# A change to a kernel

A Trainium2 kernel in raw Bass. Each change is traced through the code before it is run; then its result is given, and at the end why.

## The inputs

From the reference program:

~~~python
D_MODEL = 1024
BATCH = 1
SEQ = 256
DEPTH = 2
GRID_W = 64
CTX_LEN = 256
N_SUB = 3
D_FF = 2816
NA_HEADS = 8
NA_HEAD_DIM = 64
NA_KH = 8
NA_KW = 16
ML_HEADS = 4
ML_HEAD_DIM = 128
ML_CHUNK = 128
ROPE_THETA = 10000.0
SG_CHUNK = 128
SG_WIDTH = 2048
SG_GROUPS = 8
NA_WIDTH = NA_HEADS * NA_HEAD_DIM
ML_WIDTH = ML_HEADS * ML_HEAD_DIM
MIX_WIDTH = NA_WIDTH + ML_WIDTH
N_GATES = 4 * ML_HEADS
P_EVEN = 3 * NA_WIDTH + 4 * ML_WIDTH + N_GATES
SPLITS = (NA_WIDTH, 2 * NA_WIDTH, 3 * NA_WIDTH, 3 * NA_WIDTH + ML_WIDTH, 3 * NA_WIDTH + 2 * ML_WIDTH,
          3 * NA_WIDTH + 3 * ML_WIDTH, 3 * NA_WIDTH + 4 * ML_WIDTH)
N_EVEN = (DEPTH + 1) // 2
N_ODD = DEPTH // 2
EPS = 1e-6
HEAD_DIM = 64
BLOCK = 128
A_HEADS = 8
A_KV_HEADS = 2
WINDOW = 128
B_HEADS = 8
FOX_BIAS_INIT = 3.0
C_HEADS = 8
IDX_HEADS = 4
IDX_DIM = 64
DSA_TOPK_MAX = 256
D_HEADS = 8
MLA_Q_RANK = 256
MLA_KV_RANK = 128
MLA_NOPE = 64
MLA_ROPE = 32
MLA_V = 64
N_EXPERTS = 16
N_GROUPS = 4
TOPK_GROUPS = 1
def setup_inputs(seed=0):
    out = dict(first_inputs(seed))
    for name, value in second_inputs(seed + 1).items():
        if name != "x":
            out[name + "_2"] = value
    return out
def setup_inputs(seed=0):
    import zlib
    import numpy as np
    out = dict(_drawn_inputs(seed))
    spreads = {}
    factors = {'na_rpb': 8.0,
     'ml_head_g': 4.599,
     'sg_ln_g': 4.643,
     'sg_ln_b': 8.0,
     'even_b_f_2': 64.0,
     'even_sinks_2': 5.742,
     'odd_q_norm_2': 8.0,
     'odd_kv_norm_2': 8.0}
    for name, (base, spread) in spreads.items():
        noise = np.random.default_rng([zlib.crc32(name.encode()), seed]).standard_normal(out[name].shape)
        drawn = base * np.exp(spread * noise) if base else spread * noise
        out[name] = jnp.asarray(drawn.astype(out[name].dtype))
    for name, factor in factors.items():
        out[name] = (out[name] * factor).astype(out[name].dtype)
    return out
~~~

## The kernel

This version passes the check below. Parts that the changes do not touch are left out, as marked.

~~~python
from contextlib import ExitStack, nullcontext
import numpy as np
import concourse.bass as bass
from concourse import mybir
F32 = mybir.dt.float32
F32R = mybir.dt.float32r
I32 = mybir.dt.int32
ALU = mybir.AluOpType
ACT = mybir.ActivationFunctionType
AX = mybir.AxisListType
P = 128
D = 1024
KC = 8
T = 256
# ... lines 15 to 20 left out
NM = 3
# ... lines 22 to 30 left out
    def mark(self, *key):
        self.at[key] = self.count
# ... lines 33 to 35 left out
    def then_inc(self, sem, n):
        return self
# ... lines 38 to 52 left out
    def wait_ge(self, signal, *key):
        n = signal.count if not key else signal.at.get(key, 0) if self.counting else signal.at[key]
        if self.heard.get(signal, 0) < n:
            self.heard[signal] = n
            self.e.wait_ge(signal.sem, n)
def bc(ap, n):
    return ap.unsqueeze(1).to_broadcast([P, n, ap.shape[-1]])
SELECTION_STEPS = 14
W1 = T + 2
HALF = T + 2
# ... lines 63 to 66 left out
        first, self.block = self.block, min(self.block + n, 18 * KC)
# ... lines 68 to 74 left out
def program(nc, dram):
# ... lines 76 to 78 left out
    def sb(where, name, shape, dt=F32):
        return where.enter_context(nc.sbuf_tensor(name, shape, dt))
    result = signal("s_result")
    act_out = signal("s_act_out")
    dve_out = signal("s_dve_out")
# ... lines 84 to 92 left out
    banks = [ctx.enter_context(nc.psum_tensor(f"bank{i}", [P, 512], F32)) for i in range(8)]
    bank_of = {}
# ... lines 95 to 97 left out
    X = sb(ctx, "X", [P, KC, 2 * T])
    hh = sb(ctx, "hh", [P, KC, HALF + W1], F32R)
    hl = sb(ctx, "hl", [P, KC, HALF + W1], F32R)
# ... lines 101 to 109 left out
    def const(where, name, shape, view=None):
# ... lines 111 to 115 left out
    ident = const(ctx, "ident", [P, P])
# ... lines 117 to 139 left out
        a.st = sb(where, f"st_{name}", [P, 4, units])
# ... lines 141 to 144 left out
        Y = sb(mx, "Y", [P, 2, D])
# ... lines 146 to 199 left out
        sg.st = sb(ph, "sst", [P, 2, 8])
    ffn_room(4, 1, 1, T, [(1, 2)])
    ev = Room()
    with ExitStack() as mx:
        ev.Y = sb(mx, "Y2", [P, 2, D])
        ev.qa = sb(mx, "e_qa", [P, 4, T])
        ev.ka = sb(mx, "e_ka", [P, T])
        ev.vA = sb(mx, "e_va", [P, 2, P])
        ev.qb = sb(mx, "e_qb", [P, 4, T])
        ev.kb = sb(mx, "e_kb", [P, 4, T])
        ev.vB = sb(mx, "e_vb", [P, 2, 512])
        ev.swm = const(mx, "swdist", [P, 2, T])
        ev.cam = const(mx, "causal", [P, 2, T])
        ev.snk = const(mx, "sinks", [P, 8], dram["sinks"].partition_broadcast(P))
        ev.bf = const(mx, "bf", [8, 1])
        ev.s8 = const(mx, "sel8", [8, 8, P])
        ev.fr = sb(mx, "e_fr", [8, 3, T])
        ev.on8 = sb(mx, "e_on8", [8, T])
        ev.cc = sb(mx, "e_cc", [P, 2, 8])
        ev.rt = sb(mx, "e_rt", [P, 2])
        ev.a = attention_room(mx, "ev", T, 32)
# ... lines 221 to 249 left out
    od = Room()
    with ExitStack() as mx:
        od.Y = sb(mx, "Y3", [P, 2, D])
        od.qc = sb(mx, "o_qc", [P, 4, T])
        od.kc = sb(mx, "o_kc", [P, T])
        od.qi = sb(mx, "o_qi", [P, 2, T])
# ... lines 256 to 262 stand in the diff
        od.ch = sb(mx, "o_ch", [P, 3, T], F32R)
        od.cl = sb(mx, "o_cl", [P, 3, T], F32R)
        od.qng = const(mx, "oqn", [P, 3])
        od.dist = const(mx, "dist", [P, 2, T])
        od.cam = const(mx, "causal2", [P, 2, T], dram["causal"])
        od.ocs = const(mx, "ocs", [P, 2, T])
        od.osw = const(mx, "oswap", [P, P])
        od.sc = sb(mx, "o_sc", [P, 2, T])
        od.wk = sb(mx, "o_wk", [P, 2, T])
        od.rl = sb(mx, "o_rl", [P, 2, T])
        od.eq = sb(mx, "o_eq", [P, T])
        od.cu = sb(mx, "o_cu", [P, T])
        od.m8 = sb(mx, "o_m8", [P, 8])
        od.cn = sb(mx, "o_cn", [P, 2])
        od.on = sb(mx, "o_on", [P, T])
# ... lines 278 to 284 stand in the diff
    seqs = [[2, 3, 0, 1], [3, 2, 1, 0]]
    pairs = [(step, d, h) for step in range(2) for d in range(2) for h in range(4)]
# ... lines 287 to 289 left out
    NA = [("na", qb, h) for pair in range(4) for qb in range(2) for h in (2 * pair, 2 * pair + 1)]
    EV = units_of(["sw"]) + [("fo", qb, h) for half in range(2) for qb in range(2) for h in range(4 * half, 4 * half + 4)]
    OD = units_of(["la", "ds"])
# ... lines 293 to 296 left out
    def half_rows(h):
        return slice(64 * (h % 2), 64 * (h % 2) + 64)
# ... lines 299 to 306 left out
    def tensor_program(e):
        w = Lane(e)
        order.clear()
        st = Room()
        st.tile, st.turn, st.kept, st.drain, st.host, st.units = 0, 0, set(), {}, False, iter(())
        mods = ModSums()
        def mm(out, lhsT, rhs, start, stop):
            return e.matmul(out, lhsT, rhs, start=start, stop=stop, skip_group_check=True)
        def claim(b, key, by, *drained):
            if b in st.drain:
                w.wait_ge(*st.drain[b])
            st.drain[b] = (by, *drained)
            bank_of[key] = b
            return banks[b]
        def bank(key, by, *drained):
            while st.turn % 8 in st.kept:
                st.turn += 1
            st.turn += 1
            return claim((st.turn - 1) % 8, key, by, *drained)
# ... lines 326 to 338 left out
        def pad():
            n = -st.tile % TILES
            if n:
# ... lines 342 to 347 stand in the diff
                if slab is not None:
                    result.mark("slab", slab)
            elif slab is not None:
                ins.then_inc(*result("slab", slab))
        def wmm(name, out, xh, xl, first, last, *key):
            h, l, slab = tiles([name])
            mm(out, h, xh, first, False)
            mm(out, h, xl, False, False)
            ended(mm(out, l, xh, False, last), slab, last, key)
# ... lines 357 to 418 left out
        def ffn(u, nm):
            f = ffns[u]
            l, j, n, nw = f.l, f.j, f.n, len(f.terms)
            for half, nf in enumerate(f.parts):
# ... lines 423 to 439 left out
                last = half == len(f.parts) - 1
# ... lines 441 to 453 left out
        def attention(name, units, a, logits, values, pv_banks):
            for u in range(len(units) + 4):
# ... lines 456 to 460 left out
                if 0 <= v < len(units):
# ... lines 462 to 466 left out
                    ins.then_inc(*result("turned", name, v))
                v = u - 4
                if 0 <= v:
# ... lines 470 to 476 left out
                    for k in range(nk):
                        ins = mm(b[:, o:o + 64], a.ET[:, v % 3, P * k:P * k + P], values(kd, h, k), k == 0, k == nk - 1)
                    ins.then_inc(*result("pv", name, v))
                yield
# ... lines 481 to 486 stand in the diff
                ins = e.transpose(b[:, P * q:P * q + P], y[:, q, P * c:P * c + P], ident[:])
            ins.then_inc(*result("turn", name, c))
        def project(name, chunks, c0, n, h, by, *key, m0=0, every=0):
# ... lines 490 to 504 left out
        def out_proj(name, part, nk, h, after):
            for d in range(KC):
                b = bank((name, d), dve_out, name, d)
                for k in range(nk):
                    w.wait_ge(dve_out, *h(k))
                    wmm((name, d, k), b[:, 0:T], *part(k), k == 0, k == nk - 1, name, d)
                after(d - 1)
            result.mark("h read", name)
            after(KC - 1)
# ... lines 514 to 518 left out
        def h_part(k):
# ... lines 520 to 523 left out
        def sum_of(i, k, *x):
            w.wait_ge(dve_out, *x)
            ins = mm(st.sums[:, 0:T], ones[:], X[:, k, 0:T], k == 0, k == KC - 1)
            if k == KC - 1:
                ins.then_inc(*result("sum", i))
# ... lines 529 to 531 left out
        def mixer0():
# ... lines 533 to 536 left out
            def logits(u, kd, qb, hd, b):
# ... lines 538 to 540 left out
            def values(kd, hd, k):
# ... lines 542 to 555 left out
            def rotate(name, src):
                for hp in range(2):
                    b = bank((name, hp), dve_out, name, hp)
                    w.wait_ge(dve_out, "mk", 3)
                    w.wait_ge(const_in["swap"], 0)
                    mm(b[:].rearrange("p (h t) -> p h t", h=2), ml.swap[:], src[:, 2 * hp:2 * hp + 2, 0:T],
                       True, True).then_inc(*result(name, hp))
# ... lines 563 to 629 left out
        def gating_mixer():
# ... lines 631 to 663 left out
            def part(d, half):
                o = T * (d % 2) if d < 6 else 0
                b = banks[bank_of["sgout", d]][:, o:o + T]
                for k in range(8 * half, 8 * half + 8):
                    w.wait_ge(dve_out, "z", k)
                    wmm(("sgout", d, k), b, zh[half][:, k % 8, :], zl[half][:, k % 8, :], k == 0 and (d > 5 or d % 2 == 0), k == 15,
                        "sgout", d)
# ... lines 671 to 683 left out
        def even_mixer():
            def h(k):
                return ("zl", 6, k)
            def logits(u, kd, qb, hd, b):
# ... lines 688 to 699 left out
            def values(kd, hd, k):
# ... lines 701 to 718 left out
            b = bank(("ecc",), dve_out, "ecc")
            w.wait_ge(dve_out, "cum")
            for q in range(2):
# ... lines 722 to 739 stand in the diff
                    turned(0, bank(("turn", "ev", 0), dve_out, "turn l", "ev", 0))
                attend(2)
                project("ein", 1, 10, T, h, dve_out, "ekb", m0=m)
                if m == 3:
                    turned(1, bank(("turn", "ev", 1), dve_out, "turn l", "ev", 1))
# ... lines 745 to 753 stand in the diff
                if d == 4:
                    turned(2, claim(3, ("turn", "ev", 2), dve_out, "turn l", "ev", 2))
# ... lines 756 to 759 left out
            ends = [claim(d - 6, ("wo0", d), dve_out, "wo0", d)[:, 0:T] for d in (6, 7)]
# ... lines 761 to 781 left out
        def selection():
            for qb in range(2):
                n = P * (qb + 1)
                for hd in range(4):
                    r = half_rows(hd)
                    b = bank(("idx", qb, hd), act_out, "idx", qb, hd)
                    w.wait_ge(act_out, "oqi", 1)
                    mm(b[:, 0:n], od.qi[r, hd // 2, P * qb:P * qb + P], od.ki[r, 0:n], True, True).then_inc(*result("idx", qb, hd))
                    yield
                for _ in range(SELECTION_STEPS):
                    yield
        def pump(n):
            for _ in range(n):
                next(st.selection, None)
# ... lines 796 to 826 stand in the diff
                w.wait_ge(by, *ready)
# ... lines 828 to 874 stand in the diff
            b = bank(("aff", l), act_out, "aff", l)
# ... lines 876 to 913 left out
            def group(g, n):
                S = n // P
                blocks = [(s_, slice(P * s_, P * s_ + P)) for s_ in range(S)]
                turn = [0]
# ... lines 918 to 1017 left out
        st.host = True
        ffn(1, 0)
        st.host = False
# ... lines 1021 to 1040 left out
    def scalar_program(e):
        w = Lane(e)
        st = Room()
        st.tile, st.split, st.selection, st.units = 0, 0, iter(()), iter(())
        def split_upto(n):
            while st.split < min(n, len(order)):
# ... lines 1047 to 1050 left out
                e.activation(wh[i % NB][:], raw[i % NR][:], ACT.Copy).then_inc(*slab_high(i))
                st.split += 1
        def taken(n):
            for i in range(-(-st.tile // TILES), -(-(st.tile + n) // TILES)):
                split_upto(i + NB)
# ... lines 1056 to 1061 stand in the diff
        def sqrt_table(*key):
            w.wait_ge(dve_out, "ones")
            act(warm[:], ones[:, 0:1], ACT.Sqrt, key=("warm", *key))
        def square(nm, n, k, *x):
# ... lines 1066 to 1072 left out
            e.activation((sq4 if n == T else sq)[:, k % deep, :], X[:, k, 0:n], ACT.Square).then_inc(*act_out("square", nm, k))
        def fold_shift(nm, *free):
            row, shift, _ = fold_terms[nm]
# ... lines 1076 to 1078 left out
            e.activation(hh[:, :, o:o + 2], mvec(row, shift).unsqueeze(2).to_broadcast([P, KC, 2]), ACT.Copy).then_inc(*act_out("shift", nm))
# ... lines 1080 to 1098 left out
        def norm(nm, terms, tmp, *h_free):
            if h_free:
                w.wait_ge(result, "h read", *h_free)
            for u in range(KC * len(terms)):
                wi, k = divmod(u, KC)
                row, shift, _ = terms[wi]
# ... lines 1105 to 1109 left out
        def ffn(u, nm):
            f = ffns[u]
            n = f.n
            for half, nf in enumerate(f.parts):
# ... lines 1114 to 1131 left out
                last = half == len(f.parts) - 1
# ... lines 1133 to 1145 left out
        def attention(name, units, a):
# ... lines 1147 to 1170 left out
        def attend(n):
            for _ in range(n):
                next(st.units, None)
        def turn_out(name, c, h_free):
            w.wait_ge(result, "turn", name, c)
            w.wait_ge(result, "h read", *h_free)
            e.activation(hh[:, c, 0:T], banks[bank_of["turn", name, c]][:, 0:T], ACT.Copy).then_inc(*act_out("turn h", name, c))
# ... lines 1178 to 1352 left out
        def even_mixer():
# ... lines 1354 to 1377 left out
            def turned(i):
                w.wait_ge(result, "turn", "ev", i)
                e.activation(hh[:, 2 * i:2 * i + 2, T:2 * T], banks[bank_of["turn", "ev", i]][:].rearrange("p (c t) -> p c t", c=2),
                             ACT.Copy).then_inc(*act_out("turn h", "ev", i))
# ... lines 1382 to 1398 left out
        def selection():
# ... lines 1400 to 1410 left out
        def pump(n):
            for _ in range(n):
                next(st.selection, None)
# ... lines 1414 to 1465 stand in the diff
            w.wait_ge(dve_out, *before)
            w.wait_ge(result, *before)
            e.activation(q.rows[:], banks[bank_of["aff", l]][0:16, 0:T], ACT.Sigmoid).then_inc(*act_out("aff", l))
            for s_ in range(2):
                for half in range(2):
                    w.wait_ge(result, "xt", l, s_, half)
                    e.activation(q.Xt[:, s_, 512 * half:512 * half + 512], banks[bank_of["xt", l, s_, half]][:],
                                 ACT.Copy).then_inc(*act_out("xt", l, s_, half))
            def group(g, n):
# ... lines 1475 to 1479 left out
                w.wait_ge(result, "h read", *(("moe", l, g - 1) if g else ("wo0", "wo1")[l:l + 1]))
                for d in range(KC):
                    w.wait_ge(result, "xe", l, g, d)
                    e.activation(hh[:, d, 0:n], banks[bank_of["xe", l, g, d]][:, 0:n], ACT.Copy).then_inc(*act_out("xe", l, g, d))
# ... lines 1484 to 1553 left out
    def vector_program(e):
        w = Lane(e)
        st = Room()
        st.tile, st.split, st.host, st.selection, st.units = 0, 0, False, iter(()), iter(())
        mods = ModSums()
        def split_upto(n):
            while st.split < min(n, len(order)):
                i = st.split
                w.wait_ge(slab_high, i)
                e.tensor_tensor(wl[i % NB][:], raw[i % NR][:], wh[i % NB][:].bitcast(F32), ALU.subtract).then_inc(*slab_low(i))
                st.split += 1
        def taken(n):
            for i in range(-(-st.tile // TILES), -(-(st.tile + n) // TILES)):
                if st.host and i:
                    mod_sums()
                    for n_ in mods.advance(4):
                        mod_block(n_)
                split_upto(i + NB)
# ... lines 1572 to 1577 stand in the diff
            g, k = divmod(n, KC)
            src = mring[:, n % NM, :]
            w.wait_ge(mod_in[n % NM], n)
            for who in range(both(g)):
                acc, c = macc[:, g % 2, who, :], cvec[:, k, who:who + 1]
                if k == 0:
                    w.wait_ge(result, "macc read", g - 2)
                    e.tensor_scalar(acc, src, c, None, ALU.mult).then_inc(*dve_out("block", n, who))
                else:
                    w.wait_ge(dve_out, "block", n - 1, who)
                    e.scalar_tensor_tensor(acc, src, c, acc, ALU.mult, ALU.add).then_inc(*dve_out("block", n, who))
# ... lines 1589 to 1631 left out
        def fold_begin(nm):
# ... lines 1633 to 1635 left out
            row, shift, scale = fold_terms[nm]
# ... lines 1637 to 1652 left out
        def norm(nm, g, terms, n, tmp):
# ... lines 1654 to 1661 left out
            for u in range(U + 1):
                if nm == 0 and u == 10:
                    split_upto(1)
                if u < U:
                    wi, k = divmod(u, KC)
# ... lines 1667 to 1673 left out
                if u:
                    wi, k = divmod(u - 1, KC)
# ... lines 1676 to 1748 left out
                    e.tensor_reduce(mx, b[:, 0:n], AX.X, ALU.max).then_inc(*dve_out("mx", name, u))
# ... lines 1750 to 1773 left out
        def attend(n):
            for _ in range(n):
                next(st.units, None)
        def heads_of(y, qb, c):
            return y[:, qb, c:c + 512].rearrange("p (q h d) -> p q h d", q=1, d=64), 1
        def turn_out(name, c):
            w.wait_ge(act_out, "turn h", name, c)
            e.tensor_tensor(hl[:, c, 0:T], banks[bank_of["turn", name, c]][:, 0:T], hh[:, c, 0:T].bitcast(F32),
                            ALU.subtract).then_inc(*dve_out("turn l", name, c))
        def residual(name, d, scale=None, o=0):
            b = banks[bank_of[name, d]][:, o:o + T]
            w.wait_ge(result, name, d)
            behind()
            if scale is None:
                e.scalar_tensor_tensor(X[:, d, 0:T], X[:, d, 0:T], ALPHA, b, ALU.mult, ALU.add).then_inc(*dve_out(name, d))
            else:
                e.scalar_tensor_tensor(X[:, d, 0:T], b, scale[:, d:d + 1], X[:, d, 0:T], ALU.mult,
                                       ALU.add).then_inc(*dve_out(name, d))
# ... lines 1792 to 1846 left out
                e.tensor_tensor(src[:, :, 0:T], src[:, :, 0:T], bc(ml.cs[:, 0, :], 4), ALU.mult).then_inc(*dve_out(name, "cos"))
                behind()
                e.tensor_tensor(src[:, :, 0:T], src[:, :, 0:T], ml.r1[:], ALU.add).then_inc(*dve_out(name, "done"))
# ... lines 1850 to 1898 left out
            def update(n, unit):
                step, d, h = unit
                x = 4 * d + h
                w.wait_ge(result, "outer", n)
                if n >= 16:
                    w.wait_ge(result, "num", n - 16)
                if n >= 8:
                    w.wait_ge(dve_out, "ct", n - 8)
                e.scalar_tensor_tensor(ml.CT[:, x, :], ml.CT[:, x, :], ml.APB[:, d, step, h:h + 1], banks[bank_of["outer", n]][:, 0:129],
                                       ALU.mult, ALU.add).then_inc(*dve_out("ct", n))
# ... lines 1909 to 1929 left out
                e.tensor_tensor(ml.SW[:, i % 3, :], ml.W[:, i % 3, :], b[:, 2 * P:3 * P], ALU.mult).then_inc(*dve_out("sw", i))
# ... lines 1931 to 2075 left out
        def even_mixer():
# ... lines 2077 to 2131 left out
            def turned(i):
                w.wait_ge(act_out, "turn h", "ev", i)
                e.tensor_tensor(hl[:, 2 * i:2 * i + 2, T:2 * T], banks[bank_of["turn", "ev", i]][:].rearrange("p (c t) -> p c t", c=2),
                                hh[:, 2 * i:2 * i + 2, T:2 * T].bitcast(F32), ALU.subtract).then_inc(*dve_out("turn l", "ev", i))
# ... lines 2136 to 2159 left out
        def selection():
# ... lines 2161 to 2163 left out
            for qb in range(2):
# ... lines 2165 to 2180 left out
                src = s
                for it in range(8):
                    behind()
                    e.max(od.m8[:], src).then_inc(*dve_out("top", qb, it))
                    if it < 7:
                        dst = od.wk[:, it % 2, 0:n]
                        behind()
                        e.match_replace(dst, od.m8[:], src, -3e38).then_inc(*dve_out("less", qb, it))
                        src = dst
# ... lines 2190 to 2204 left out
                e.scalar_tensor_tensor(eq, cu, od.cn[:, 1:2], eq, ALU.is_le, ALU.mult).then_inc(*dve_out("eq kept", qb))
# ... lines 2206 to 2215 left out
        def pump(n):
            for _ in range(n):
                next(st.selection, None)
# ... lines 2219 to 2307 stand in the diff
            one = q.gs[:, 1, :].rearrange("p (q g) -> p q g", q=2)
            def step(ins, *key):
# ... lines 2310 to 2324 left out
            src, dst, tmp = g4[0], g4[1], g4[2]
# ... lines 2326 to 2331 left out
            step(e.tensor_tensor(tmp, tmp, bc(q.first[:, 0:4], 2), ALU.mult), "order")
            behind()
            step(e.tensor_reduce(q.sm[:, 1, :], tmp, AX.X, ALU.max), "first")
# ... lines 2335 to 2440 left out
        st.host = True
        ffn(1, 0)
        st.host = False
# ... lines 2444 to 2464 left out
    def pool_program(e):
# ... lines 2466 to 2488 left out
        for u in range(16):
            if u >= 2:
                w.wait_ge(dve_out, "bias sum", u - 2)
            _, qb, h = NA[u]
# ... lines 2493 to 2502 left out
        for l, before in ((0, "even phase"), (1, "odd phase")):
# ... lines 2504 to 2538 left out
    dram["wstream"] = nc.dram_tensor("in_wstream", (len(order), P, SLAB), F32, kind="ExternalInput").ap()
# ... lines 2540 to 2546 left out
    def _(e):
        sync_program(e)
    @block.gpsimd
    def _(e):
        pool_program(e)
    @block.scalar
    def _(e):
        scalar_program(e)
    @block.vector
    def _(e):
        vector_program(e)
    @block.tensor
    def _(e):
# ... lines 2560 to 2563 left out
def shape_constants():
# ... lines 2565 to 2567 left out
    sw = np.zeros((P, P), f)
# ... lines 2569 to 2574 left out
    co, si = np.cos(ang).astype(f).T, np.sin(ang).astype(f).T
    cs = np.zeros((P, 2, T), f)
    cs[:, 0] = np.repeat(co, 2, 0)
    cs[0::2, 1] = -si
    cs[1::2, 1] = si
    c["mlcs"] = cs
# ... lines 2581 to 2596 stand in the diff
        for i in range(n):
# ... lines 2598 to 2612 left out
    st = np.clip(col - 8, 0, 48)
# ... lines 2614 to 2651 left out
def stream(a, order):
    def cols(w, parts):
        out = []
        for p in parts:
            out.append(np.zeros((w.shape[0], p), np.float32) if isinstance(p, int) else w[:, p[0]:p[1]])
        return np.concatenate(out, 1)
# ... lines 2658 to 2664 left out
    qa = [(64 * h, 64 * h + 64) for c in range(4) for h in (c, c + 4)]
# ... lines 2666 to 2678 stand in the diff
        if n in two or n == "sgin":
# ... lines 2680 to 2701 left out
def kernel(**inputs):
# ... lines 2703 to 2707 left out
    dram = {n: nc.dram_tensor("in_" + n, v.shape, F32, kind="ExternalInput").ap() for n, v in arrays.items()}
    dram["out"] = nc.dram_tensor("out_0", (P, KC, T), F32, kind="ExternalOutput").ap()
    order = program(nc, dram)
# ... lines 2711 to 2714 left out
~~~

## The check

Each version is built for the chip and then run in the instruction-level simulator with its race detector on. The run must end, and the outputs must be finite and agree with the reference within bounds. A version can fail by a data race, a semaphore race, a deadlock, NaN or inf, wrong values, a read of memory that it has not written, or a refusal by the build. The simulator fills memory that was never written with NaN and refuses most reads of bytes that still belong to an earlier tile. The race detector takes semaphore waits and drains, with what follows from them, as order. Queue order serves between TensorE's matmuls and transposes, except in the row-tile case below; on another engine it does not order a compute instruction's write after an earlier compute instruction's read, whatever the distance. It also counts as data races, when nothing orders them, two engines on one PSUM bank and 32-partition quadrant, reads included; two matmuls from different row tiles of one tiling mode into one bank and quadrant; and two Pool instructions in which different Q7 cores both read or both write the same 16 partitions, the cores being counted from each operand's start partition. A wait on an engine's compute instruction covers its earlier compute instructions. Most reads of SBUF or PSUM bytes last written under another tensor's name are refused, padding included.

## Change 1, to the kernel above

~~~diff
--- before.py
+++ after.py
@@ -256,7 +256,7 @@
         od.ki = sb(mx, "o_ki", [P, T])
         od.vw = sb(mx, "o_vw", [P, 2, P])
         od.wi = sb(mx, "o_wi", [P, 2, 4])
-        od.kf = sb(mx, "o_kf", [P, 8, T])
+        od.kn = sb(mx, "o_kn", [P, 4, T])
         od.vD = sb(mx, "o_vd", [P, 2, 512])
         od.kr = sb(mx, "o_kr", [P, T])
         od.cq = sb(mx, "o_cq", [P, 3, T])
@@ -278,7 +278,7 @@
         od.dd = sb(mx, "o_dd", [P, 2, T])
         od.rt = sb(mx, "o_rt", [P, 2, T])
         od.a = attention_room(mx, "od", T, 32)
-    od.qf = X[:, :, T:2 * T]
+    od.qn, od.qr = X[:, 0:4, T:2 * T], X[:, 4:6, T:2 * T]
     od.lsq = sq[:].rearrange("p a (b t) -> p (a b) t", b=2)
     moe_room(1)
     order = []
@@ -342,6 +342,10 @@
                 order[-1].extend([None] * n)
                 result.mark("slab", st.tile // TILES)
                 st.tile += n
+        def pad4():
+            n = -st.tile % 4
+            order[-1].extend([None] * n)
+            st.tile += n
         def ended(ins, slab, last, key):
             if last:
                 ins.then_inc(*result(*key))
@@ -481,6 +485,21 @@
         def attend(n):
             for _ in range(n):
                 next(st.units, None)
+        def turn_pair(name, y, i, b):
+            for c in range(2):
+                for q in range(2):
+                    ins = e.transpose(b[:, T * c + P * q:T * c + P * q + P], y[:, q, T * i + P * c:T * i + P * c + P], ident[:])
+            ins.then_inc(*result("turn", name, i))
+        def where(d):
+            return banks[5 + d // 2][:, T * (d % 2):T * (d % 2) + T]
+        def out_banks(out):
+            for d in range(0, 6, 2):
+                claim(5 + d // 2, (out, d), dve_out, out, d + 1)
+                bank_of[out, d + 1] = 5 + d // 2
+        def out_part(out, name, d, b, ks, first, last):
+            for k in ks:
+                w.wait_ge(dve_out, "turn l", name, k // 2)
+                wmm((out, d, k), b, hh[:, k, T:2 * T], hl[:, k, T:2 * T], k == first and (d > 5 or d % 2 == 0), k == last, out, d)
         def turn_out(name, y, c):
             b = bank(("turn", name, c), dve_out, "turn l", name, c)
             for q in range(2):
@@ -722,18 +741,10 @@
                 ins = e.transpose(b[:, 8 * q:8 * q + 8], ev.fr[:, 1, P * q:P * q + P], ident[0:8, 0:8])
             ins.then_inc(*result("ecc"))
             def turned(i, b):
-                w.wait_ge(dve_out, "y", "ev", (0, 1, 2, 3)[i] if i > 1 else 1)
-                for c in range(2):
-                    for q in range(2):
-                        ins = e.transpose(b[:, T * c + P * q:T * c + P * q + P], ev.Y[:, q, T * i + P * c:T * i + P * c + P], ident[:])
-                ins.then_inc(*result("turn", "ev", i))
+                w.wait_ge(dve_out, "y", "ev", max(i, 1))
+                turn_pair("ev", ev.Y, i, b)
             def part(d, b, k0, k1):
-                for k in range(k0, k1):
-                    w.wait_ge(dve_out, "turn l", "ev", k // 2)
-                    wmm(("wo0", d, k), b, hh[:, k, T:2 * T], hl[:, k, T:2 * T], k == 0 and (d > 5 or d % 2 == 0), k == KC - 1,
-                        "wo0", d)
-            def where(d):
-                return banks[5 + d // 2][:, T * (d % 2):T * (d % 2) + T]
+                out_part("wo0", "ev", d, b, range(k0, k1), 0, KC - 1)
             for m in range(4):
                 project("ein", 1, 6, T, h, dve_out, "eqb", m0=m)
                 if m == 3:
@@ -745,9 +756,7 @@
                 attend(2)
             result.mark("h read", "ein")
             pad()
-            for d in range(0, 6, 2):
-                claim(5 + d // 2, ("wo0", d), dve_out, "wo0", d + 1)
-                bank_of["wo0", d + 1] = 5 + d // 2
+            out_banks("wo0")
             for d in range(6):
                 part(d, where(d), 0, 4)
                 attend(1)
@@ -796,31 +805,26 @@
         def odd_mixer():
             def h(k):
                 return ("sp", 8, k)
-            def p(chunks, c0, key, steps=0):
-                for m in range(chunks):
+            def p(chunks, c0, key, m0=0, steps=0):
+                for m in range(m0, m0 + chunks):
                     b = bank((key, m), act_out, key, m)
                     for k in range(KC):
                         w.wait_ge(dve_out, *h(k))
                         wmm(("oin", c0 + m, k), b[:, 0:T], hh[:, k, 0:T], hl[:, k, 0:T], k == 0, k == KC - 1, key, m)
-                    pump(steps)
+                        if steps and k % 2:
+                            attend(1)
+                            pump(steps)
             st.selection = iter(())
-            p(1, 7, "oki")
-            p(2, 5, "oqi")
+            p(2, 8, "ocq")
+            p(1, 10, "ock")
+            p(1, 11, "okr")
             project_tok("oin", 12, P, 2, h, dve_out, "ovw")
-            st.selection = selection()
-            p(1, 11, "okr", 3)
-            p(2, 8, "ocq", 3)
-            p(1, 10, "ock", 3)
-            p(2, 0, "oqc", 1)
             b = bank(("ossq",), dve_out, "omean")
             for lo, n in ((0, 2), (2, 1)):
                 for k in range(lo, lo + n):
                     w.wait_ge(act_out, "osq", k)
                     ins = mm(b[:, P * lo:P * lo + T], ones[:], od.lsq[:, k, :], k == lo, k == lo + n - 1)
             ins.then_inc(*result("ossq"))
-            p(2, 2, "oqd", 1)
-            p(1, 4, "okc", 1)
-            result.mark("h read", "oin")
             def rotate(key, src, by, *ready):
                 n = src.shape[1]
                 b = bank(key, dve_out, *key)
@@ -828,47 +832,92 @@
                 w.wait_ge(const_in["oswap"], 0)
                 mm(b[:, 0:n * T].rearrange("p (h t) -> p h t", h=n), od.osw[:], src, True, True).then_inc(*result(*key))
             rotate(("rot", "kr"), od.kr[:].unsqueeze(1), act_out, "okr", 0)
-            for hd in range(8):
-                b = bank(("uq", hd), act_out, "uq", hd)
+            p(1, 7, "oki")
+            p(2, 5, "oqi")
+            p(1, 0, "oqc")
+            st.selection = selection()
+            def q_part(m):
+                b = bank(("uq", m), act_out, "uq", m)
                 for k in range(2):
                     w.wait_ge(dve_out, "ocl", k)
-                    wmm(("uq", hd, k), b[:, 0:T], od.ch[:, k, :], od.cl[:, k, :], k == 0, k == 1, "uq", hd)
+                    wmm(("uq", m, k), b[:, 0:T], od.ch[:, k, :], od.cl[:, k, :], k == 0, k == 1, "uq", m)
                 pump(1)
-                if hd % 2 and hd > 1:
-                    rotate(("rot", hd - 3), od.qf[:, hd - 3:hd - 1, :], act_out, "uq", hd - 2)
-            for hd in range(8):
-                b = bank(("ukvk", hd), act_out, "ukvk", hd)
+            q_part(4)
+            q_part(5)
+            for m in range(4):
+                q_part(m)
+                if m == 0:
+                    rotate(("rot", "qr"), od.qr, act_out, "uq", 5)
+            for m in range(4):
+                b = bank(("ukvk", m), act_out, "ukvk", m)
                 w.wait_ge(dve_out, "ocl", 2)
-                wmm(("ukvk", hd), b[:, 0:T], od.ch[:, 2, :], od.cl[:, 2, :], True, True, "ukvk", hd)
-                if hd == 1:
-                    rotate(("rot", 6), od.qf[:, 6:8, :], act_out, "uq", 7)
+                wmm(("ukvk", m), b[:, 0:T], od.ch[:, 2, :], od.cl[:, 2, :], True, True, "ukvk", m)
                 pump(1)
+            pad4()
             bs = [bank(("ovd", q), act_out, "ovd", q) for q in range(2)]
             wmov([("ukvv", m) for m in range(4)], [b[:] for b in bs], [od.ch[:, 2, P * q:P * q + P] for q in range(2)],
                  [od.cl[:, 2, P * q:P * q + P] for q in range(2)], True, True, "ovd")
-            pad()
             def logits(u, kd, qb, hd, b):
                 n = P * (qb + 1)
+                q = slice(P * qb, P * qb + P)
+                r = half_rows(hd)
                 if kd == "la":
-                    w.wait_ge(dve_out, "okf")
-                    return mm(b[:, 0:n], od.qf[0:96, hd, P * qb:P * qb + P], od.kf[0:96, hd, 0:n], True, True)
-                if hd == 0 and qb == 0:
-                    pump(100)
-                r = half_rows(hd)
+                    w.wait_ge(act_out, "ukvk", hd // 2)
+                    w.wait_ge(act_out, "uq", hd // 2)
+                    mm(b[:, 0:n], od.qn[r, hd // 2, q], od.kn[r, hd // 2, 0:n], True, False)
+                    w.wait_ge(dve_out, "done", "rot", "qr")
+                    w.wait_ge(dve_out, "done", "rot", "kr")
+                    r = slice(32 * (hd % 4), 32 * (hd % 4) + 32)
+                    return mm(b[:, 0:n], od.qr[r, hd // 4, q], od.kr[r, 0:n], False, True)
                 w.wait_ge(act_out, "okc", 0)
-                return mm(b[:, 0:n], od.qc[r, hd // 2, P * qb:P * qb + P], od.kc[r, 0:n], True, True)
+                w.wait_ge(act_out, "oqc", hd // 2)
+                return mm(b[:, 0:n], od.qc[r, hd // 2, q], od.kc[r, 0:n], True, True)
             def values(kd, hd, k):
                 w.wait_ge(act_out, "ovd", 1)
                 w.wait_ge(dve_out, "ovw", 1)
                 return od.vD[:, k, 64 * hd:64 * hd + 64] if kd == "la" else od.vw[:, k, 0:64]
-            for _ in attention("od", OD, od.a, logits, values, (4, 5)):
-                pump(2)
-            w.wait_ge(dve_out, "y", "od", 3)
-            for c in range(KC):
-                turn_out("od", od.Y, c)
+            def turned(i, b):
+                w.wait_ge(dve_out, "y", "od", 1 if i > 1 else 3)
+                turn_pair("od", od.Y, i, b)
+            def part(d, b, k0, k1):
+                out_part("wo1", "od", d, b, range(k0, k1), 4, 3)
+            st.kept.update(range(5))
+            st.units = attention("od", OD, od.a, logits, values, (4,))
+            p(3, 0, "oqc", m0=1, steps=2)
+            p(1, 4, "okc", steps=2)
+            result.mark("h read", "oin")
+            pump(100)
+            pad()
+            attend(4)
+            for i in (2, 3):
+                turned(i, bank(("turn", "od", i), dve_out, "turn l", "od", i))
+                attend(1)
+            out_banks("wo1")
+            for d in range(6):
+                for k in (4, 6):
+                    part(d, where(d), k, k + 2)
+                    attend(1)
+            ends = [claim(d - 6, ("wo1", d), dve_out, "wo1", d)[:, 0:T] for d in (6, 7)]
+            part(6, ends[0], 4, 6)
+            attend(1)
+            part(6, ends[0], 6, 8)
+            attend(1)
+            st.kept.difference_update((2, 3, 4))
+            st.kept.update((5, 6, 7))
+            part(7, ends[1], 4, 6)
+            for i in (0, 1):
+                turned(i, bank(("turn", "od", i), dve_out, "turn l", "od", i))
             result.mark("odd phase")
+            part(7, ends[1], 6, 8)
             sums_begin(2)
-            out_proj("wo1", h_part, KC, lambda k: ("turn l", "od", k), lambda d: sum_of(2, d, "wo1", d) if d >= 0 else None)
+            for d in range(KC):
+                part(d, where(d) if d < 6 else ends[d - 6], 0, 4)
+                if d > 1:
+                    sum_of(2, d - 2, "wo1", d - 2)
+            result.mark("h read", "wo1")
+            for d in (KC - 2, KC - 1):
+                sum_of(2, d, "wo1", d)
+            st.kept.difference_update((0, 1, 5, 6, 7))
         def moe(l):
             q = moes[l]
             nm = 7 + 2 * l
@@ -1056,6 +1105,8 @@
             st.tile += n
         def pad():
             st.tile += -st.tile % TILES
+        def pad4():
+            st.tile += -st.tile % 4
         def act(*a, key, **kw):
             w.wait_ge(act_out)
             e.activation(*a, **kw).then_inc(*act_out(*key))
@@ -1414,52 +1465,71 @@
         def odd_mixer():
             w.wait_ge(dve_out, "moe 0")
             w.wait_ge(result, "moe 0")
-            def p(chunks, key, dst, scale=1.0, steps=0):
-                for m in range(chunks):
+            def p(chunks, key, dst, scale=1.0, m0=0, steps=0):
+                for m in range(m0, m0 + chunks):
                     taken(KC)
+                    for _ in range(4 if steps else 0):
+                        attend(1)
+                        pump(steps)
                     w.wait_ge(result, key, m)
                     e.activation(dst(m), banks[bank_of[key, m]][:, 0:T], ACT.Copy, scale=scale).then_inc(*act_out(key, m))
-                    pump(steps)
-            p(1, "oki", lambda m: od.ki[:])
-            p(2, "oqi", lambda m: od.qi[:, m, :], 0.125)
+            def query(m):
+                return od.qc[:, m, :]
+            p(2, "ocq", lambda m: od.cq[:, m, :])
+            p(1, "ock", lambda m: od.cq[:, 2, :])
+            for k in range(3):
+                w.wait_ge(act_out, *(("ocq", k) if k < 2 else ("ock", 0)))
+                e.activation(od.lsq[:, k, :], od.cq[:, k, :], ACT.Square).then_inc(*act_out("osq", k))
+            p(1, "okr", lambda m: od.kr[:])
             taken(KC)
-            st.selection = selection()
-            p(1, "okr", lambda m: od.kr[:], steps=3)
-            p(2, "ocq", lambda m: od.cq[:, m, :], steps=3)
-            p(1, "ock", lambda m: od.cq[:, 2, :], steps=3)
-            w.wait_ge(act_out)
-            for k in range(3):
-                e.activation(od.lsq[:, k, :], od.cq[:, k, :], ACT.Square).then_inc(*act_out("osq", k))
-            p(2, "oqc", lambda m: od.qc[:, m, :], 0.125, 1)
             w.wait_ge(dve_out, "omean")
             e.activation(rs[:], rs[:], ACT.Sqrt).then_inc(*act_out("oroot"))
-            p(2, "oqd", lambda m: od.qc[:, 2 + m, :], 0.125, 1)
+            p(1, "oki", lambda m: od.ki[:])
             for k in range(3):
                 w.wait_ge(dve_out, "oc", k)
                 e.activation(od.ch[:, k, :], od.cq[:, k, :], ACT.Copy).then_inc(*act_out("och", k))
-            p(1, "okc", lambda m: od.kc[:], steps=1)
-            for h in range(8):
+            p(2, "oqi", lambda m: od.qi[:, m, :], 0.125)
+            p(1, "oqc", query, 0.125)
+            st.selection = selection()
+            def q_part(m):
                 taken(2)
-                w.wait_ge(result, "uq", h)
-                e.activation(od.qf[:, h, :], banks[bank_of["uq", h]][:, 0:T], ACT.Copy,
-                             scale=float(96.0 ** -0.5)).then_inc(*act_out("uq", h))
+                w.wait_ge(result, "uq", m)
+                e.activation(od.qr[:, m - 4, :] if m > 3 else od.qn[:, m, :], banks[bank_of["uq", m]][:, 0:T], ACT.Copy,
+                             scale=float(96.0 ** -0.5)).then_inc(*act_out("uq", m))
                 pump(1)
-            for h in range(8):
+            for m in (4, 5, 0, 1, 2, 3):
+                q_part(m)
+            for m in range(4):
                 taken(1)
-                w.wait_ge(result, "ukvk", h)
-                e.activation(od.kf[:, h, :], banks[bank_of["ukvk", h]][:, 0:T], ACT.Copy).then_inc(*act_out("ukvk", h))
+                w.wait_ge(result, "ukvk", m)
+                e.activation(od.kn[:, m, :], banks[bank_of["ukvk", m]][:, 0:T], ACT.Copy).then_inc(*act_out("ukvk", m))
                 pump(1)
+            pad4()
             taken(4)
             w.wait_ge(result, "ovd")
             for q in range(2):
                 e.activation(od.vD[:, q, :], banks[bank_of["ovd", q]][:], ACT.Copy).then_inc(*act_out("ovd", q))
+            st.units = attention("od", OD, od.a)
+            p(3, "oqc", query, 0.125, m0=1, steps=2)
+            p(1, "okc", lambda m: od.kc[:], steps=2)
+            pump(100)
             pad()
-            for _ in attention("od", OD, od.a):
-                pump(2)
-            for c in range(KC):
-                turn_out("od", c, ["oin"])
+            attend(4)
+            def turned(i):
+                w.wait_ge(result, "turn", "od", i)
+                e.activation(hh[:, 2 * i:2 * i + 2, T:2 * T], banks[bank_of["turn", "od", i]][:].rearrange("p (c t) -> p c t", c=2),
+                             ACT.Copy).then_inc(*act_out("turn h", "od", i))
+            for i in (2, 3):
+                turned(i)
+                attend(1)
+            for _ in range(14):
+                attend(1)
+                taken(2)
+            taken(2)
+            for i in (0, 1):
+                turned(i)
             act_out.mark("odd phase")
-            taken(8 * KC)
+            taken(2 + 4 * KC)
         def moe(l, *before):
             q = moes[l]
             w.wait_ge(result, "aff", l)
@@ -1572,6 +1642,8 @@
             st.tile += n
         def pad():
             st.tile += -st.tile % TILES
+        def pad4():
+            st.tile += -st.tile % 4
         def behind():
             w.wait_ge(dve_out)
         def mod_block(n):
@@ -2219,89 +2291,91 @@
         def odd_mixer():
             w.wait_ge(act_out, "moe 0")
             w.wait_ge(result, "moe 0")
-            taken(3 * KC)
+            taken(4 * KC)
             taken(KC)
-            w.wait_ge(result, "ovw")
-            for q in range(2):
-                behind()
-                e.tensor_copy(od.vw[:, q, :], banks[bank_of["ovw", q]][:, 0:P]).then_inc(*dve_out("ovw", q))
-                behind()
-                e.tensor_scalar(od.wi[:, q, :], od.vw[:, q, 64:68], 0.5, None, ALU.mult).then_inc(*dve_out("owi", q))
-            st.selection = selection()
-            for steps in (3, 3, 3, 3):
-                taken(KC)
-                pump(steps)
-            for _ in range(2):
-                taken(KC)
-                pump(1)
             b = banks[bank_of["ossq",]]
             w.wait_ge(result, "ossq")
             for lo, n in ((0, 2), (2, 1)):
                 e.tensor_scalar(rs[:, P * lo:P * lo + T], b[:, P * lo:P * lo + T], 1.0 / (P * n), 1e-6, ALU.mult,
                                 ALU.add).then_inc(*dve_out("omean"))
-            for _ in range(2):
-                taken(KC)
-                pump(1)
+            w.wait_ge(result, "ovw")
+            for q in range(2):
+                e.tensor_copy(od.vw[:, q, :], banks[bank_of["ovw", q]][:, 0:P]).then_inc(*dve_out("ovw", q))
+            w.wait_ge(dve_out, "ovw", 1)
+            e.tensor_scalar(od.wi[:], od.vw[:, :, 64:68], 0.5, None, ALU.mult).then_inc(*dve_out("owi"))
+            taken(KC)
             w.wait_ge(act_out, "oroot")
             e.reciprocal(rs[:], rs[:]).then_inc(*dve_out("ors"))
             w.wait_ge(const_in["oqn"], 0)
+            w.wait_ge(dve_out, "ors")
             for k in range(3):
                 o = T * (k // 2)
-                w.wait_ge(dve_out, "ors")
                 w.wait_ge(act_out, "osq", k)
                 e.scalar_tensor_tensor(od.cq[:, k, :], od.cq[:, k, :], od.qng[:, k:k + 1], rs[:, o:o + T], ALU.mult,
                                        ALU.mult).then_inc(*dve_out("oc", k))
+            for k in range(3):
                 w.wait_ge(act_out, "och", k)
                 e.tensor_tensor(od.cl[:, k, :], od.cq[:, k, :], od.ch[:, k, :].bitcast(F32), ALU.subtract).then_inc(*dve_out("ocl", k))
-            taken(KC)
-            pump(1)
-            r = slice(64, 96)
             def rotate(key, src):
                 n = src.shape[1]
-                o = banks[bank_of[key]][:, 0:n * T].rearrange("p (h t) -> p h t", h=n)
                 w.wait_ge(result, *key)
                 w.wait_ge(const_in["ocs"], 0)
+                e.tensor_tensor(od.rt[:, 0:n, :], banks[bank_of[key]][:, 0:n * T].rearrange("p (h t) -> p h t", h=n), bc(od.ocs[:, 1, :], n),
+                                ALU.mult).then_inc(*dve_out(*key))
+                e.tensor_tensor(src, src, bc(od.ocs[:, 0, :], n), ALU.mult).then_inc(*dve_out("cos", *key))
                 behind()
-                e.tensor_tensor(od.rt[r, 0:n, :], o[r], od.ocs[r, 1, :].unsqueeze(1).to_broadcast([32, n, T]), ALU.mult).then_inc(*dve_out(*key))
-                behind()
-                e.tensor_tensor(src[r], src[r], od.ocs[r, 0, :].unsqueeze(1).to_broadcast([32, n, T]), ALU.mult).then_inc(*dve_out("cos", *key))
-                behind()
-                e.tensor_tensor(src[r], src[r], od.rt[r, 0:n, :], ALU.add).then_inc(*dve_out("done", *key))
+                e.tensor_tensor(src, src, od.rt[:, 0:n, :], ALU.add).then_inc(*dve_out("done", *key))
             rotate(("rot", "kr"), od.kr[:].unsqueeze(1))
-            for h in range(8):
+            taken(2 * KC)
+            taken(KC)
+            st.selection = selection()
+            for m in (4, 5, 0, 1, 2, 3):
                 taken(2)
+                if m == 0:
+                    behind()
+                    rotate(("rot", "qr"), od.qr)
                 pump(1)
-                if h % 2 and h > 1:
-                    rotate(("rot", h - 3), od.qf[:, h - 3:h - 1, :])
-            for h in range(8):
+            for m in range(4):
                 taken(1)
-                if h == 1:
-                    rotate(("rot", 6), od.qf[:, 6:8, :])
                 pump(1)
-            w.wait_ge(act_out, "ukvk", 7)
-            behind()
-            e.tensor_copy(od.kf[r, :, :], od.kr[r, :].unsqueeze(1).to_broadcast([32, 8, T])).then_inc(*dve_out("okf"))
+            pad4()
             taken(4)
-            pad()
             def logits(u, kd, qb, h, b):
                 n = P * (qb + 1)
                 if kd == "la":
                     w.wait_ge(const_in["causal2"], 0)
                     e.tensor_tensor(b[:, 0:n], b[:, 0:n], od.cam[:, qb, 0:n], ALU.add).then_inc(*dve_out("od biased", u))
                     return
-                if h == 0 and qb == 0:
-                    pump(100)
                 slope = -float(np.float32(2.0) ** np.float32(-(h + 1)))
                 w.wait_ge(dve_out, "dd")
                 e.scalar_tensor_tensor(b[:, 0:n], od.dd[:, qb, 0:n], slope, b[:, 0:n], ALU.mult, ALU.add).then_inc(*dve_out("od biased", u))
-            for _ in attention("od", OD, od.a, logits, lambda g: heads_of(od.Y, g % 2, 512 if g < 2 else 0)):
-                pump(2)
-            for c in range(KC):
-                turn_out("od", c)
+            st.units = attention("od", OD, od.a, logits, lambda g: heads_of(od.Y, g % 2, 512 if g < 2 else 0))
+            for _ in range(4):
+                taken(KC)
+                for _ in range(4):
+                    attend(1)
+                    pump(2)
+            pump(100)
+            pad()
+            attend(4)
+            def turned(i):
+                w.wait_ge(act_out, "turn h", "od", i)
+                e.tensor_tensor(hl[:, 2 * i:2 * i + 2, T:2 * T], banks[bank_of["turn", "od", i]][:].rearrange("p (c t) -> p c t", c=2),
+                                hh[:, 2 * i:2 * i + 2, T:2 * T].bitcast(F32), ALU.subtract).then_inc(*dve_out("turn l", "od", i))
+            for i in (2, 3):
+                turned(i)
+                attend(1)
+            for _ in range(14):
+                attend(1)
+                taken(2)
+            taken(2)
+            for i in (0, 1):
+                turned(i)
             dve_out.mark("odd phase")
+            taken(2 + 4 * KC)
             for d in range(KC):
-                taken(KC)
-                residual("wo1", d)
+                w.wait_ge(result, "wo1", d | 1 if d < 6 else d)
+                residual("wo1", d, None, T * (d % 2) if d < 6 else 0)
         def moe(l, *before):
             q = moes[l]
             aff, sl, m1, e1, e2, gt = q.R
@@ -2581,16 +2655,10 @@
     inv = (f(10000.0) ** (-np.arange(16, dtype=f) / f(16))).astype(f)
     ang = pos.astype(f)[:, None] * inv
     co, si = np.cos(ang).astype(f).T, np.sin(ang).astype(f).T
-    cs = np.zeros((P, 2, T), f)
-    cs[:, 0] = 1
-    cs[64:80, 0] = co
-    cs[80:96, 0] = co
-    cs[64:80, 1] = -si
-    cs[80:96, 1] = si
-    c["ocs"] = cs
+    c["ocs"] = np.ascontiguousarray(np.stack([np.concatenate([co, co] * 4), np.concatenate([-si, si] * 4)], 1))
     sw = np.zeros((P, P), f)
-    for i in range(16):
-        sw[64 + i, 80 + i] = sw[80 + i, 64 + i] = 1
+    for i in range(P):
+        sw[i, i ^ 16] = 1
     c["oswap"] = sw
     for n in (4, 8):
         s = np.zeros((n, n, P), f)
@@ -2666,13 +2734,13 @@
     ein = cols(ei, qa + [(512, 2304), (2304, 2312), 120])
     oi = a["odd_w_in_2"][0]
     oin = cols(oi, [(0, 512), (512, 576), (512, 576), (640, 896), (896, 960), (896, 960), (964, 1220), (1220, 1348),
-                    64, (1348, 1380), 32, (576, 640), (960, 964), 60])
+                    (1348, 1380), (1348, 1380), (1348, 1380), (1348, 1380), (576, 640), (960, 964), 60])
     uq = a["odd_w_uq_2"][0]
     ukv = a["odd_w_ukv_2"][0]
     two = {"min": mi, "mgate": mg, "ein": ein, "oin": oin,
-           "uq": cols(uq, [x for h in range(8) for x in ((96 * h, 96 * h + 96), 32)])}
+           "uq": cols(uq, [(96 * h, 96 * h + 64) for h in range(8)] + [(96 * h + 64, 96 * h + 96) for h in range(8)])}
     outs = {"mout": a["mix_w_out"][0], "sgout": a["sg_w_out"][0], "wo0": a["w_o_2"][0], "wo1": a["w_o_2"][1]}
-    ukvk = cols(ukv, [x for h in range(8) for x in ((128 * h, 128 * h + 64), 64)])
+    ukvk = cols(ukv, [(128 * h, 128 * h + 64) for h in range(8)])
     ukvv = cols(ukv, [(128 * h + 64, 128 * h + 128) for h in range(8)])
     def tile(name):
         n = name[0]
~~~

### Trace

1. The diff, in order.
- Rooms: `od.kf` [P,8,T] becomes `od.kn` [P,4,T]; `od.qf` becomes `od.qn` (X chunks 0-3) and `od.qr` (X chunks 4-5).
- Tensor helpers: `pad4`, `turn_pair`, `where`, `out_banks` (banks 5-7), `out_part`; the even mixer is rewritten through them.
- Tensor `odd_mixer`: projections reordered, 6 "uq" and 4 "ukvk" chunks, two-matmul "la" logits, banks 0-4 kept, attention and selection interleaved inside the last four projection chunks, output projection overlapped.
- Scalar and vector: the same order, counts of `taken`, `attend`, `pump`, new `turned`.
- Constants: `ocs`, `oswap` for four 32-row groups.
- Stream: "oin", "uq", "ukvk" columns rearranged.

2. Even mixer. `max(i, 1)` gives 1,1,2,3 for i=0..3; the old expression gave 1,1,2,3. `out_part(..., 0, KC - 1)` gives start at k=0 and stop at k=7, as before. `out_banks("wo0")` makes the same three claims. Nothing changes.

3. Layout. "uq" is 8×64 = 512 columns, then 8×32 = 256, so chunks 0-3 hold nope pairs and chunks 4-5 hold rope. Head 5: nope in chunk 2, rows 64-127; rope in chunk 5, rows 32-63. The code reads `od.qn[r, 2]` and `od.qr[32:64, 1]`. Head 7 reads rows 96-127 of index 1, which matches. `od.kr` holds four copies of 32 columns. `i ^ 16` swaps halves in each 32-row group; `ocs` stacks 128 rows of (co,co) and (-si,si) to [128,2,T]. These agree.

4. Do the two "la" matmuls race as row tiles? The first has K=64 and the second K=32, both into bank b. They belong to different tiling modes, whereas the check counts different row tiles of one mode. Starts 0/32/64/96 are legal row positions by the Trainium skill's TensorE page. This is not a counted conflict.

5. Tile counts. Tensor output part: d=0..5 gives 6×2×2 = 24, d=6 gives 4, and d=7 gives 2, making 30 before turns 0 and 1; then 2, then 8×4 = 32. Scalar and vector: 14×2 + 2 = 30, then 2 + 32. Equal. Before "ovd": 9×8 = 72 tiles, then 12 and 4, so 88, on all three. 88 is a multiple of 4, so `pad4` changes nothing if the mixer starts at one; the start and TILES are in omitted lines.

6. Attention steps. `OD` has 32 units, so 36 turns. Tensor: 4 chunks × 4 odd k = 16, then 4, 2, 12, 2, sum 36. Scalar and vector: 16 + 4 + 2 + 14 = 36. Equal.

7. Bank supply while `st.kept` holds 0-4. `bank` skips kept numbers:
`while st.turn % 8 in st.kept: st.turn += 1`
so it cycles through 5, 6, 7 only. Each chunk of the late `p` claims one bank at its start, `b = bank((key, m), act_out, key, m)`, whose drain is ACT's copy of that same chunk. Inside the chunk, after each odd k, come `attend(1)` and `pump(2)`. `pump` runs `selection`, which also calls `bank(("idx", qb, hd), act_out, ...)`. Can three idx claims fall inside one chunk?

8. Counting tensor selection steps. Per qb the generator yields 4 times with an idx claim, then SELECTION_STEPS = 14 times idle.
- Steps 1-4: idx of qb 0. Steps 5-18: idle. Steps 19-22: idx of qb 1. Steps 23-36: idle.
- Before the late `p`, `q_part` runs six times with `pump(1)` and the "ukvk" loop four times: steps 1-10.
- Late `p`, m=1: four pumps of 2, steps 11-18, all idle.
- Late `p`, m=2: k=1 takes steps 19 and 20, k=3 takes steps 21 and 22. All four idx claims of qb 1 lie inside this one chunk.

9. Following m=2. Let its bank be X, and the other free banks Y and Z. The claim sets `st.drain[X] = (act_out, "oqc", 2)`. After k=1: step 19 claims Y, step 20 claims Z. After k=3: step 21 calls `bank` for idx (1, 2). The cycle of three returns to X, and `claim` runs
`if b in st.drain: w.wait_ge(*st.drain[b])`
so TensorE waits for ACT's "oqc" 2. If attention itself drew from `bank`, the cycle would reach X sooner, not later.

10. Can ACT reach that point? ACT does `w.wait_ge(result, key, m)` with ("oqc", 2) before its copy. That result is incremented by the last matmul of the chunk, at k=7, which sits behind the wait in TensorE's program. ACT cannot increment without it, and TensorE cannot issue k=4..7 without ACT.

11. Could the wait be elided? `wait_ge` drops it only when `heard` for act_out is already at least that count. Nothing TensorE waits on before step 21 can legitimately come after ACT's "oqc" 2: ACT's selection and attention steps up to there precede that copy in ACT's order. A later count would itself block. The wait is emitted. Here the pump sits inside an open accumulation.

12. The remaining places, briefly. `od.wi[:]` from `od.vw[:, :, 64:68]` has matching [P,2,4] shapes and waits for "ovw" 1. Turns 2 and 3 wait for y group 1, which is the "la" half at columns 512 up, and turns 0 and 1 wait for group 3. `kept` is then emptied of 2, 3, 4, and all five remaining numbers are released at the end. No earlier fault shows in the printed lines.

13. Weighing. The cycle of step 9 depends on fixed Python counts (10 prior steps, 14 idle yields, three free banks), not on timing. It is met on every schedule, during the third query chunk. TensorE should stop for ever on ACT's copy of a chunk it has not finished, and the other engines should stop behind it.

Verdict before the run: it deadlocks (chance of passing: 4 in 100).

### Result

The version deadlocked.

~~~text
DeadlockException: Deadlock detected!
simulate(): machine quiescent with 41 timeline(s) still parked — deadlock:
  core 0 I-1245: parked on SemWait { wait: SyncWait { sync_type: semaphore, id: 101, ant_name: Some("s_act_out"), wait_mode: sem_ge_imm, wait_value: Some(840), wait_reg: None }, receive_overhead_ns: 8 }
  core 0 I-26188: parked on SemWait { wait: SyncWait { sync_type: semaphore, id: 101, ant_name: Some("s_act_out"), wait_mode: sem_ge_imm, wait_value: Some(784), wait_reg: None }, receive_overhead_ns: 29 }
  core 0 I-4133: parked on SemWait { wait: SyncWait { sync_type: semaphore, id: 100, ant_name: Some("s_result"), wait_mode: sem_ge_imm, wait_value: Some(962), wait_reg: None }, receive_overhead_ns: 8 }
~~~

## Trying a fix

Step 9 found it: an s_act_out wait, likely the 784, is TensorE's for "oqc" 2; an s_result wait, likely the 962, is ACT's. The open bank must stay reserved. Likewise, vector `taken(2 + 4 * KC)` before any "wo1" residual can block `sum_of` if TILES is small.

~~~diff
--- before.py
+++ after.py
@@ -809,4 +809,6 @@
                 for m in range(m0, m0 + chunks):
                     b = bank((key, m), act_out, key, m)
+                    if steps:
+                        st.kept.add(bank_of[key, m])
                     for k in range(KC):
                         w.wait_ge(dve_out, *h(k))
@@ -815,4 +817,5 @@
                             attend(1)
                             pump(steps)
+                    st.kept.discard(bank_of[key, m])
             st.selection = iter(())
             p(2, 8, "ocq")
@@ -2373,6 +2376,7 @@
                 turned(i)
             dve_out.mark("odd phase")
-            taken(2 + 4 * KC)
+            taken(2)
             for d in range(KC):
+                taken(4)
                 w.wait_ge(result, "wo1", d | 1 if d < 6 else d)
                 residual("wo1", d, None, T * (d % 2) if d < 6 else 0)
~~~

With the open bank in `st.kept`, the four idx claims alternate over two banks and wait only for ACT's idx steps 19 and 20, which precede its "oqc" 2 copy. The vector counts still sum to 2 + 32, and each residual now precedes the slab waits of later chunks. The left-out bodies of `attention` and `selection`, and bank use near the end of the attention, remain the risk of a second, hidden fault. Chance of passing: 73 in 100.

The patched version passed the check.

The run confirms that both changes together pass, not either alone; it was not run on a chip. Reserving the open bank cures the fault, leaving "idx" two banks instead of three. The vector hunk guessed at the left-out TILES; it delays slab splits behind residuals, perhaps needlessly. The forecast's "wait only for ACT's idx steps 19 and 20" is false: step 20 reclaims chunk 1's bank, drained by "oqc" 1.

## Why change 1 failed

The deciding rule comes from the code: `claim` reuses a bank only after its recorded drain, so that drain must not depend on matmuls queued behind the claim. Before the change `p` called `pump(steps)` after the last k, with the chunk's matmuls already issued, and banks 0-4 were not yet withheld there. A chip would hang too; the Trainium skill's page on debugging hangs lists unsatisfiable semaphore waits as a cause.

The trace in hindsight. The verdict before the run was right, and for the right cause: steps 8 and 9 decided it. The result agrees with step 11 that the wait is not elided. Steps 5, 6 and 11 rested partly on left-out lines: the tile helpers, `units_of` and the ScalarE selection body. Step 5 compared tile totals and did not test how slab waits are ordered against the residual waits. The failing run stopped before that part, and the patched version passed with it already reordered, so neither shows whether the old order would have blocked.

To carry over. When bank-claiming work is interleaved inside an open accumulation, count the claims between its first and last matmul against the banks left in the rotation. If the rotation can return to the open bank, its drain wait depends on matmuls queued behind it.
